# A change to a kernel

A Trainium2 kernel in Tile. Each change is traced through the code before it is run; then its result is given, and at the end why.

## The inputs

From the reference program:

~~~python
D_MODEL = 2048
BATCH = 1
SEQ = 512
DEPTH = 1
MEM_LEN = 256
MIX_W = D_MODEL
LRU_W = MIX_W // 4
LRU_BLOCKS = 4
LRU_CONV = 4
LRU_C = 8.0
ML_W = 3 * MIX_W // 8
ML_HEADS = 4
ML_DH = ML_W // ML_HEADS
ML_QKV_BLOCK = 4
ML_CONV = 4
ML_CHUNK = 128
MO_W = MIX_W - LRU_W - ML_W
MO_HEADS = 6
MO_DH = MO_W // MO_HEADS
MOBA_BLOCK = 256
MOBA_TOPK = 3
MOBA_Q_CHUNK = 16
XA_HEADS = 4
XA_DH = 128
XA_W = XA_HEADS * XA_DH
RMS_EPS = 1e-6
LN_EPS = 1e-5
NEG_INF = -1e30
SPLIT_SIZES = (LRU_W, LRU_W, ML_W, ML_W, ML_W, ML_HEADS, ML_HEADS, MO_W, MO_W, MO_W, MO_W)
IN_COLS = sum(SPLIT_SIZES)
SPLIT_POINTS = tuple(int(v) for v in np.cumsum(SPLIT_SIZES)[:-1])
N_MEM = 256
EPS = 1e-6
NEG = -1e30
POOL_WINDOWS = (2, 4, 8, 16)
POOL_GROUPS = 4
POOL_GW = D_MODEL // 8
POOL_W = POOL_GROUPS * POOL_GW
SWA_CONFIGS = ((128, 1), (512, 4), (2048, 16))
SWA_GROUPS = 3
SWA_HPG = 4
SWA_HEADS = SWA_GROUPS * SWA_HPG
HEAD_DIM = 128
SWA_QKV = SWA_HEADS * HEAD_DIM
BLK = 128
GLA_HEADS = 4
def setup_inputs(seed=0):
    out = dict(first_inputs(seed))
    for name, value in second_inputs(seed + 1).items():
        if name != "x":
            out[name + "_2"] = value
    return out
def setup_inputs(seed=0):
    import zlib
    import numpy as np
    out = dict(_drawn_inputs(seed))
    spreads = {}
    factors = {'lru_ba': 8.0,
     'lru_bx': 8.0,
     'ml_conv_b': 3.846,
     'ml_bi': 8.0,
     'ml_norm_g': 5.972,
     'xa_norm_g': 8.0,
     'mem_norm_g': 8.0,
     'g_mem_2': 8.0,
     'pool_scale_2': 21.849,
     'w_alpha_2': 4.757,
     'b_alpha_2': 8.0,
     'g_gla_2': 8.0,
     'w_br_swa_2': 3.183}
    for name, (base, spread) in spreads.items():
        noise = np.random.default_rng([zlib.crc32(name.encode()), seed]).standard_normal(out[name].shape)
        drawn = base * np.exp(spread * noise) if base else spread * noise
        out[name] = jnp.asarray(drawn.astype(out[name].dtype))
    for name, factor in factors.items():
        out[name] = (out[name] * factor).astype(out[name].dtype)
    return out
~~~

## The kernel

This version passes the check below. Parts that the changes do not touch are left out, as marked.

~~~python
from contextlib import ExitStack
import concourse.bass as bass
import concourse.tile as tile
from concourse import mybir
from concourse.masks import make_identity
from concourse._compat import with_exitstack
F32 = mybir.dt.float32
F32R = mybir.dt.float32r
I32 = mybir.dt.int32
AF = mybir.ActivationFunctionType
ALU = mybir.AluOpType
AX = mybir.AxisListType
P = 128
T = 512
D = 2048
KD = 16
BIG = 1e30
ML_H = 4
ML_DH = 192
MO_H = 6
SWA_HPG = 4
MO_SLOPES = [2.0 ** (-2.0 * (i + 1)) for i in range(4)] + [2.0 ** (-1.0), 2.0 ** (-3.0)]
SWA_SLOPES = [2.0 ** (-8.0 * (i + 1) / 12.0) for i in range(12)]
ISQ128 = 128.0 ** -0.5
PAR = {}
_n = 0
for _name, _c in [("mix_g", 16), ("lru_cw", 16), ("lru_cb", 4), ("lru_ba", 4), ("lru_bx", 4), ("lru_lam", 4),
                  ("ml_cw", 24), ("ml_cb", 6), ("ml_g", 6), ("xa_g", 16), ("mem_g", 16), ("fin_g", 16),
                  ("pre_g", 16), ("post_g", 16), ("mem2_g", 16), ("b_merge", 64), ("pool_s", 8),
                  ("b_alpha", 4), ("g_gla", 8)]:
    PAR[_name] = (_n, _c)
    _n += _c
NPAR = _n
@with_exitstack
def kernel_body(ctx: ExitStack, tc: tile.TileContext, I: dict, out: bass.AP, dbg=None):
    nc = tc.nc
    dbg = dbg or {}
    cst = ctx.enter_context(tc.tile_pool(name="cst", bufs=1))
    wp = ctx.enter_context(tc.tile_pool(name="wp", bufs=2))
    hs = ctx.enter_context(tc.tile_pool(name="hs", bufs=1))
    io = ctx.enter_context(tc.tile_pool(name="io", bufs=2))
    dr = ctx.enter_context(tc.tile_pool(name="dr", bufs=1, space=bass.MemoryType.DRAM))
    lin = ctx.enter_context(tc.tile_pool(name="lin", bufs=3, space=bass.MemoryType.PSUM))
    mx = ctx.enter_context(tc.tile_pool(name="mx", bufs=3, space=bass.MemoryType.PSUM))
    tp = ctx.enter_context(tc.tile_pool(name="tp", bufs=2, space=bass.MemoryType.PSUM))
    LD = nc.sync
    ST = nc.sync
    def mxp():
        return mx.tile([P, T], F32, tag="mx", name="mx")
    def tpp():
        return tp.tile([P, T], F32, tag="tp", name="tp")
    ident = cst.tile([P, P], F32, name="ident")
    make_identity(nc, ident)
    ones = cst.tile([P, P], F32, name="ones")
    nc.vector.memset(ones, 1.0)
    par = cst.tile([P, NPAR], F32, name="par")
    LD.dma_start(par, I["cpar"])
    def pc(name, j=0, n=1):
        o = PAR[name][0] + j
        return par[:, o:o + n]
    hpar = cst.tile([P, 96], F32, name="hpar")
    HPO = {}
    o = 0
    for name in ("lru_ba", "lru_bx", "b_merge", "pool_s", "ml_g", "g_gla"):
        n = PAR[name][1]
        HPO[name] = o
        nc.vector.tensor_scalar_mul(hpar[:, o:o + n], pc(name, 0, n), 0.5)
        o += n
    gg = cst.tile([P, KD], F32, name="gg")
    nc.vector.tensor_tensor(gg, pc("fin_g", 0, KD), pc("pre_g", 0, KD), op=ALU.mult)
    def hc(name, j):
        return hpar[:, HPO[name] + j:HPO[name] + j + 1]
    dm = cst.tile([P, T], F32, name="dm")
    nc.gpsimd.iota(dm, pattern=[[1, T]], base=-384, channel_multiplier=-1, allow_small_or_imprecise_dtypes=True)
    dw = cst.tile([P, 256], F32, name="dw")
    nc.gpsimd.tensor_copy(dw, dm[:, 256:512])
    nc.gpsimd.affine_select(dm, dm, pattern=[[-1, T]], compare_op=ALU.is_ge, fill=-BIG, base=384, channel_multiplier=1)
    nc.gpsimd.affine_select(dw, dw, pattern=[[-1, 256]], compare_op=ALU.is_ge, fill=-BIG, base=128, channel_multiplier=1)
    nc.gpsimd.affine_select(dw, dw, pattern=[[1, 256]], compare_op=ALU.is_ge, fill=-BIG, base=0, channel_multiplier=-1)
    d32 = cst.tile([P, P], F32, name="d32")
    nc.gpsimd.affine_select(d32.rearrange("p (a b) -> p a b", b=32),
                            dm[:, 384:512].rearrange("p (a b) -> p a b", b=32),
                            pattern=[[32, 4], [0, 32]], compare_op=ALU.is_ge, fill=-BIG, base=31,
                            channel_multiplier=-1)
    def reset_mask(pool, tag, parts, chunk, bufs=1):
        t = pool.tile([P, T], F32, tag=tag, name=f"r{chunk}", bufs=bufs)[:parts]
        nc.gpsimd.memset(t, 1.0)
        nc.gpsimd.memset(t.rearrange("p (a b) -> p a b", b=chunk)[:, :, 0:1], 0.0)
        return t
    def split_tiles():
        return (wp.tile([P, 1024], F32R, tag="whi", name="whi", bufs=2),
                wp.tile([P, 1024], F32R, tag="wlo", name="wlo", bufs=2))
    def split_w(src, n):
        hi, lo = split_tiles()
        split_to(hi[:, :n], lo[:, :n], src)
        return hi, lo
    def load_w(src):
        raw = wp.tile([P, 2048], F32, tag="raw", name="raw", bufs=3)
        LD.dma_start(raw[:, :src.shape[1]], src)
        return raw
    def split_to(hi, lo, src):
        nc.scalar.copy(hi, src)
        nc.vector.tensor_tensor(lo, src, hi.bitcast(F32), op=ALU.subtract)
    class Plain:
        def __init__(self, tiles, per=4):
            self.t, self.per = tiles, per
        def hi(self, kt):
            return self.t[kt // self.per][:, 0, kt % self.per]
        def lo(self, kt):
            return self.t[kt // self.per][:, 1, kt % self.per]
    def slot(i, shape, dt=F32, name="sl"):
        return hs.tile(shape, dt, tag=f"s{i}", name=f"{name}{i}")
    def plain(slots):
        return Plain([slot(i, [P, 2, 4, T], F32R, "h") if isinstance(i, int) else i for i in slots])
    def mm3(ps, whi, wlo, H, kt, first, last):
        nc.tensor.matmul(ps, whi, H.hi(kt), start=first, stop=False)
        nc.tensor.matmul(ps, whi, H.lo(kt), start=False, stop=False)
        nc.tensor.matmul(ps, wlo, H.hi(kt), start=False, stop=last)
    def linp():
        return lin.tile([P, T], F32, tag="lin", name="lin")
    def proj_T(units, nk, H, evac):
        ct = 0
        ps = None
        for u in units:
            raw = load_w(u)
            for hf in range(2):
                whi, wlo = split_w(raw[:, hf * 1024:(hf + 1) * 1024], 1024)
                for b in range(8):
                    kt = (hf * 8 + b) % nk
                    if kt == 0:
                        ps = linp()
                    s = slice(b * P, (b + 1) * P)
                    mm3(ps, whi[:, s], wlo[:, s], H, kt, kt == 0, kt == nk - 1)
                    if kt == nk - 1:
                        evac(ct, ps)
                        ct += 1
    def proj_K(units, H, k0, nk, evac):
        for ct in range(units.shape[0]):
            raw = load_w(units[ct])
            ps = linp()
            i = 0
            while i < nk:
                n = min(nk - i, (nk + 1) // 2 if nk > 8 else nk)
                whi, wlo = split_w(raw[:, i * P:(i + n) * P], n * P)
                for b in range(n):
                    s = slice(b * P, (b + 1) * P)
                    mm3(ps, whi[:, s], wlo[:, s], H, k0 + i + b, i + b == 0, i + b == nk - 1)
                i += n
            evac(ct, ps)
    SM = ("a", "b", "s2", "s1", "s4", "s3", "d")
    HSRC = {"s1": ("c", "d", ALU.add), "s2": ("s1", "a", ALU.subtract), "s3": ("a", "c", ALU.subtract),
            "s4": ("b", "s2", ALU.subtract)}
    WSRC = {"a": "11", "b": "21", "s2": "t2", "s3": "t3", "s1": "t1", "s4": "22", "d": "t4"}
    WSUM = {"t1": ("12", "11"), "t2": ("22", "t1"), "t3": ("22", "12"), "t4": ("21", "t2")}
    MDST = {"a": (("11", None), ("21", None)), "b": (("11", "11"),), "s2": (("21", "21"),), "s1": (("22", "21"),),
            "s4": (("12", "22"),), "s3": (("21", "21"), ("22", "22")), "d": (("21", "21"),)}
    class Combos:
        def __init__(self):
            self.t = {m: slot(i, [P, 2, 8, 256], F32R, "c") for i, m in enumerate(SM)}
        def fill(self, part, m):
            for v in ("s1", "s2") if m == "s2" else (m,):
                if v in HSRC and (v, m) != ("s1", "s1"):
                    x, y, op = HSRC[v]
                    for kg in range(2):
                        eng = nc.gpsimd if kg else nc.vector
                        eng.tensor_tensor(part[v][kg], part[x][kg], part[y][kg], op=op)
            for kg in range(2):
                ks = slice(4 * kg, 4 * kg + 4)
                split_to(self.t[m][:, 0, ks], self.t[m][:, 1, ks], part[m][kg])
        def put(self, k, h1, h2, buf):
            part = {"a": h1[:, :256], "c": h1[:, 256:], "b": h2[:, :256], "d": h2[:, 256:]}
            for m, (x, y, op) in HSRC.items():
                part[m] = buf()
                nc.gpsimd.tensor_tensor(part[m], part[x], part[y], op=op)
            return [(self.t[m][:, 0, k], self.t[m][:, 1, k], part[m]) for m in SM]
        @staticmethod
        def scale(xs, g, rb, kgs):
            for kg in kgs:
                for j in range(4):
                    x, gc = xs[kg][:, j], g(4 * kg + j)
                    if j % 2:
                        nc.vector.scalar_tensor_tensor(x, x, gc, rb, op0=ALU.mult, op1=ALU.mult)
                    else:
                        nc.scalar.activation(x, x, AF.Copy, scale=gc)
                        eng = nc.gpsimd if j else nc.vector
                        eng.tensor_tensor(x, x, rb, op=ALU.mult)
    def proj_S(units, C, fns, lead=None):
        for pr in range(0, len(units), 2):
            r1, r2 = load_w(units[pr]), load_w(units[pr + 1])
            part = {"11": r1[:, :1024], "21": r1[:, 1024:], "12": r2[:, :1024], "22": r2[:, 1024:]}
            ct = [ev_tile() for _ in range(2)]
            cc = {f"{t + 1}{j + 1}": fns[pr + j].half(ct[j], t) for j in range(2) for t in range(2)}
            f1, f2 = fns[pr].src, fns[pr + 1].src
            for m in SM:
                if lead:
                    lead(m)
                v = WSRC[m]
                for nm in ("t1", "t2") if m == "s2" else (v,):
                    if nm in WSUM and nm not in part:
                        x, y = WSUM[nm]
                        part[nm] = part[y] if nm == "t4" else wp.tile([P, 1024], F32, tag="ws", name="ws")
                        nc.gpsimd.tensor_tensor(part[nm], part[x], part[y], op=ALU.subtract)
                whi, wlo = split_w(part[v], 1024)
                ps = linp()[:, :256]
                h = C.t[m]
                for k in range(8):
                    s = slice(k * P, (k + 1) * P)
                    nc.tensor.matmul(ps, whi[:, s], h[:, 0, k], start=(k == 0), stop=False)
                    nc.tensor.matmul(ps, whi[:, s], h[:, 1, k], start=False, stop=False)
                    nc.tensor.matmul(ps, wlo[:, s], h[:, 0, k], start=False, stop=(k == 7))
                for o, x in MDST[m]:
                    p = f1(ps) if o in ("11", "21") else f2(ps)
                    if x is None:
                        nc.scalar.copy(cc[o], p)
                    else:
                        nc.vector.tensor_tensor(cc[o], cc[x], p, op=ALU.add)
            for j in range(2):
                fns[pr + j].finish(ct[j])
    def narrow(raw, n, C, scratch):
        def pack(src, i):
            t = scratch(i, [P, 8, 2 * n], F32R)
            split_to(t[:, :, :n], t[:, :, n:], src)
            return t
        w1, w2 = raw[:, 0:8], raw[:, 8:16]
        df = scratch(3, [P, 8, n], F32)
        nc.vector.tensor_tensor(df, w2, w1, op=ALU.subtract)
        p1, p2, p3 = pack(w1, 0), pack(w2, 1), pack(df, 2)
        ps = linp()
        for t, terms in enumerate((((p1, "a"), (p2, "b")), ((p1, "s1"), (p3, "d")))):
            i = 0
            for pk, m in terms:
                for k in range(8):
                    for q in range(2):
                        nc.tensor.matmul(ps[:2 * n, t * 256:(t + 1) * 256], pk[:, k], C.t[m][:, q, k],
                                         start=(i == 0), stop=(i == 31))
                        i += 1
        return ps[:2 * n]
    def sub(units, a, b):
        return [units[i] for i in range(a, b)]
    scr = {}
    def spill(name, src, view=None):
        d = dr.tile([src.shape[0], T], F32, tag=name, name=name)
        scr[name] = d
        ST.dma_start(d, src)
        if name in dbg:
            nc.gpsimd.dma_start(dbg[name], src)
    def ev_tile():
        return io.tile([P, T], F32, tag="ev", name="ev", bufs=4)
    flip = [0]
    def copy_any(dst, src):
        flip[0] ^= 1
        if flip[0]:
            nc.scalar.copy(dst, src)
        else:
            nc.vector.tensor_copy(dst, src)
    rr = None
    def rescale(t):
        if rr is not None:
            nc.vector.tensor_tensor(t, t, rr, op=ALU.mult)
    def rescale_perm(t, perm):
        if rr is not None:
            tv = t if perm is None else t.rearrange("p (c l) -> p c l", c=perm)
            rv = rr if perm is None else rr.rearrange("p (l c) -> p c l", c=perm)
            nc.vector.tensor_tensor(tv, tv, rv, op=ALU.mult)
    class Raw:
        def __init__(self, name, perm=None):
            self.name, self.perm = name, perm
        def half(self, t, i):
            if self.perm is None:
                return t[:, i * 256:(i + 1) * 256]
            n = 256 // self.perm
            return t.rearrange("p (c l) -> p c l", c=self.perm)[:, :, i * n:(i + 1) * n]
        def src(self, ps):
            return ps if self.perm is None else ps.rearrange("p (l c) -> p c l", c=self.perm)
        def finish(self, t):
            rescale_perm(t, self.perm)
            spill(self.name, t)
    class Silu2(Raw):
        def finish(self, t):
            rescale(t)
            th = io.tile([P, T], F32, tag="th", name="th")
            nc.scalar.activation(th, t, AF.Tanh, scale=0.5)
            nc.vector.scalar_tensor_tensor(t, th, 1.0, t, op0=ALU.add, op1=ALU.mult)
            spill(self.name, t)
    class Tanh(Raw):
        def __init__(self, name, bias):
            super().__init__(name)
            self.bias = bias
        def finish(self, t):
            rescale(t)
            nc.scalar.activation(t, t, AF.Tanh, scale=0.5, bias=self.bias)
            spill(self.name, t)
    def ld_stage(src, n=T):
        t = io.tile([P, T], F32, tag="st", name="st")
        LD.dma_start(t[:, :n], src)
        return t
    def ld_mix(src, parts=P):
        t = mp.tile([P, T], F32, tag="mst", name="mst", bufs=2)[:parts]
        LD.dma_start(t, src)
        return t
    def y_tile():
        return mp.tile([P, T], F32, tag="yo", name="yo", bufs=2)
    class Sq:
        def __init__(self, pool, n=T, tag="acc", bufs=2, eng=None):
            self.n, self.c, self.late = n, 0, None
            self.eng = [eng] if eng else [nc.vector, nc.gpsimd]
            self.a = [pool.tile([P, T], F32, tag=tag, name="acc", bufs=bufs)[:, :n] for _ in self.eng]
        def flush(self):
            if self.late:
                k, q = self.late
                self.eng[k].tensor_tensor(self.a[k], self.a[k], q, op=ALU.add)
                self.late = None
        def add(self, src, scale=1.0, eng=None, late=False):
            self.flush()
            k = self.c % len(self.eng)
            if self.c < len(self.eng):
                nc.scalar.activation(self.a[k], src, AF.Square, scale=scale)
            else:
                q = io.tile([P, T], F32, tag="th", name="sq")[:, :self.n]
                if eng:
                    eng.tensor_tensor(q, src, src, op=ALU.mult)
                else:
                    nc.scalar.activation(q, src, AF.Square, scale=scale)
                self.late = k, q
                if not late:
                    self.flush()
            self.c += 1
        def mean_sq(self, dst_ps, col):
            self.flush()
            m = len(self.a)
            for i in range(self.n // P):
                for k in range(m):
                    nc.tensor.matmul(dst_ps[:, col + i:col + i + 1], self.a[k][:, i * P:(i + 1) * P], ones[:, 0:1],
                                     start=(k == 0), stop=(k == m - 1))
    def rsqrt(r, x, t, n, scale, bias):
        nc.vector.tensor_scalar(t, x, scale, bias, op0=ALU.mult, op1=ALU.add)
        nc.scalar.activation(r, t, AF.Sqrt)
        nc.vector.reciprocal(r, r)
        nc.vector.scalar_tensor_tensor(t, t, -0.5, r, op0=ALU.mult, op1=ALU.mult)
        nc.vector.tensor_tensor(t, t, r, op=ALU.mult)
        nc.vector.scalar_tensor_tensor(r, t, 1.5, r, op0=ALU.add, op1=ALU.mult)
    def rstd_of(ms_ps, col, nt):
        r = io.tile([P, 8], F32, tag="rst", name="rst", bufs=4)
        rsqrt(r[:, 4:4 + nt], ms_ps[:, col:col + nt], r[:, :nt], nt, 1.0 / D, 1e-6)
        return r[:, 4:4 + nt]
    def bcast_cols(cols, nt, pool, tag, bufs=1):
        pb = mxp()
        for i in range(nt):
            dg = io.tile([P, P], F32, tag="dg", name="dg", bufs=2)
            nc.vector.tensor_scalar_mul(dg, ident, cols[:, i:i + 1])
            nc.tensor.matmul(pb[:, i * P:(i + 1) * P], ones, dg, start=True, stop=True)
        rb = pool.tile([P, nt * P], F32, tag=tag, name="rb", bufs=bufs)
        nc.scalar.copy(rb, pb[:, :nt * P])
        return rb
    def load_H(H, names):
        for kt, nm in enumerate(names):
            s = ld_stage(scr[nm])
            split_to(H.hi(kt), H.lo(kt), s)
    class MemKV:
        def __init__(self, src, g, wk_units, wv_units, pre):
            self.src, self.g, self.units, self.pre = src, g, (wk_units, wv_units), pre
            self.d = [dr.tile([P, 1024], F32, tag=f"{pre}{k}", name=f"{pre}{k}") for k in range(2)]
        def unit(self, kind, u, pv, buf):
            if kind == 0 and u == 0:
                self.sq = Sq(io, 256, "ev", 4)
            mraw = load_w(self.src[:, 4 * u:4 * u + 4].rearrange("p a b -> p (a b)"))
            raw = load_w(self.units[kind][u])
            for hf in range(2):
                ab = []
                for b in range(2):
                    x = mraw[:, (2 * hf + b) * 256:(2 * hf + b + 1) * 256]
                    gc = pc(self.g, 4 * u + 2 * hf + b)
                    t = buf(2 * hf + b, F32R).rearrange("p (a b) -> p a b", a=2)
                    mhi, mlo = t[:, 0], t[:, 1]
                    ab.append((mhi, mlo))
                    nc.scalar.activation(mhi, x, AF.Copy, scale=gc)
                    nc.vector.scalar_tensor_tensor(mlo, x, gc, mhi.bitcast(F32), op0=ALU.mult, op1=ALU.subtract)
                    if kind == 0:
                        self.sq.add(x)
                whi, wlo = split_w(raw[:, hf * 1024:(hf + 1) * 1024], 1024)
                for b, (mhi, mlo) in enumerate(ab):
                    kt = 4 * u + 2 * hf + b
                    s = slice(b * T, (b + 1) * T)
                    for r in range(2):
                        rs = slice(r * P, (r + 1) * P)
                        nc.tensor.matmul(pv[r], mhi[:, rs], whi[:, s], start=(kt == 0), stop=False)
                        nc.tensor.matmul(pv[r], mhi[:, rs], wlo[:, s], start=False, stop=False)
                        nc.tensor.matmul(pv[r], mlo[:, rs], whi[:, s], start=False, stop=(kt == KD - 1))
        def finish(self, kind, pv):
            if kind == 0:
                ms = tpp()
                self.sq.mean_sq(ms, 0)
                self.rs = cst.tile([P, 2], F32, tag="mrs", name="mrs")
                nc.vector.tensor_copy(self.rs, rstd_of(ms, 0, 2))
            d = self.d[kind]
            for r in range(2):
                t = io.tile([P, T], F32, tag="th", name="kvt")
                nc.scalar.activation(t, pv[r], AF.Copy, scale=self.rs[:, r:r + 1])
                if kind == 0:
                    pt = tpp()
                    for h in range(4):
                        nc.tensor.transpose(pt[:, h * P:(h + 1) * P], t[:, h * P:(h + 1) * P], ident)
                    nc.scalar.copy(t, pt)
                    ST.dma_start(d.rearrange("p (h b) -> p h b", h=4)[:, :, r * P:(r + 1) * P], t.rearrange("p (h b) -> p h b", h=4))
                else:
                    ST.dma_start(d[:, r * T:(r + 1) * T], t)
        def part(self, kind, buf, ps=linp):
            pv = [ps() for _ in range(2)]
            for u in range(4):
                self.unit(kind, u, pv, buf)
            self.finish(kind, pv)
    def ld_kv(pool, kv):
        kT = pool.tile([P, 4, 256], F32, tag="x4a", name="akT")
        LD.dma_start(kT.rearrange("p a b -> p (a b)"), kv[0])
        vN = [ld_stage(kv[1][:, r * T:(r + 1) * T]) for r in range(2)]
        return kT, vN
    S0 = ExitStack()
    kp_ = S0.enter_context(tc.tile_pool(name="kp0", bufs=1))
    xs = [kp_.tile([P, 4, T], F32, name=f"xc{i}") for i in range(2)]
    xl = slot(6, [P, 8, T], name="xl")
    xs += [xl[:, 0:4], xl[:, 4:8]]
    cs = slot(5, [P, 4, 4, 256], name="cs")
    halves = lambda c, t: [xs[c + i][:, :, t * 256:(t + 1) * 256] for i in range(2)]
    part = {"a": halves(0, 0), "c": halves(0, 1), "b": halves(2, 0), "d": halves(2, 1), "s1": [cs[:, 0], cs[:, 1]],
            "s2": [cs[:, 2], cs[:, 3]], "s3": halves(0, 0), "s4": [cs[:, 2], cs[:, 3]]}
    sq = Sq(io, T, "ev", 4)
    for i in range(8):
        j = 2 * (i % 2)
        LD.dma_start(xs[i // 2][:, j:j + 2], I["xT"][:, 2 * i:2 * i + 2])
        for k in range(2):
            sq.add(xs[i // 2][:, j + k], eng=nc.vector if i % 2 and k else None)
    ms = tpp()
    sq.mean_sq(ms, 0)
    rb = bcast_cols(rstd_of(ms, 0, 4), 4, io, "ev", 4)
    C = Combos()
    def lead(m):
        if m in ("a", "b"):
            C.scale(xs, lambda kt: pc("mix_g", kt), rb, (0, 1) if m == "a" else (2, 3))
        if m == "d":
            for i in range(2):
                dc = xs[i][:, :, 256:]
                (nc.gpsimd.tensor_copy if i else nc.scalar.copy)(dc, part["d"][i])
            part["d"] = halves(0, 1)
        C.fill(part, m)
    mkv = MemKV(I["memT"], "mem_g", I["xa_wk"], I["xa_wv"], "xkv")
    mkv.part(0, lambda i, dt: kp_.tile([P, T], dt, tag="kv", name="kv"))
    wl1 = I["w_in"]
    proj_S(sub(wl1, 0, 2), C, [Raw("mo_q0"), Raw("mo_k0")], lead)
    S0.close()
    PA = ExitStack()
    mp = PA.enter_context(tc.tile_pool(name="mp", bufs=1))
    def log1p_exp_neg_abs(u, a, z):
        nc.vector.scalar_tensor_tensor(a, z, -1.0, z, op0=ALU.mult, op1=ALU.max)
        nc.scalar.activation(a, a, AF.Exp, scale=-1.0)
        nc.vector.tensor_scalar_add(u, a, 1.0)
        nc.vector.scalar_tensor_tensor(a, u, -1.0, a, op0=ALU.add, op1=ALU.subtract)
        nc.scalar.activation(u, u, AF.Ln)
        nc.vector.tensor_tensor(u, u, a, op=ALU.subtract)
    XW = T + 3
    def mtile(tag, shape=None, name=None, bufs=1):
        return mp.tile(shape or [P, XW], F32, tag=tag, name=name or tag, bufs=bufs)
    def mlstm_gates():
        row = lambda tag: mtile(tag)[0:4, :T]
        ig, z, lf, b, e, tmp = (row(t) for t in ("oq", "ok", "ovN", "opT", "osc0", "osc1"))
        M = cst.tile([P, T], F32, tag="rr", name="mM")[0:4]
        gb = mp.tile([4, 2], F32, name="gb")
        LD.dma_start(gb, I["ml_b"])
        for j, (t, o) in enumerate(((ig, 0), (z, 4))):
            lo = ld_mix(scr["ml_if"][8 + o:12 + o], 4)
            LD.dma_start(t, scr["ml_if"][o:o + 4])
            nc.vector.scalar_tensor_tensor(t, t, gb[:, j:j + 1], lo, op0=ALU.add, op1=ALU.add)
        log1p_exp_neg_abs(lf, tmp, z)
        nc.vector.scalar_tensor_tensor(lf, z, 0.0, lf, op0=ALU.min, op1=ALU.subtract)
        r128 = reset_mask(mp, "mst", 4, P, 2)
        nc.vector.tensor_tensor_scan(b, r128, lf, 0.0, op0=ALU.mult, op1=ALU.add)
        nc.vector.tensor_tensor(e, ig, b, op=ALU.subtract)
        sint, wt = lf, z
        mprev = mp.tile([4, 8], F32, name="mprev")
        nc.vector.memset(mprev[:, 0:1], 0.0)
        for c in range(4):
            s = slice(c * P, (c + 1) * P)
            nc.vector.tensor_tensor_scan(M[:, s], e[:, s], e[:, s], mprev[:, c:c + 1], op0=ALU.max, op1=ALU.max)
            nc.scalar.activation(sint[:, s], M[:, s], AF.Exp, scale=-1.0, bias=mprev[:, c:c + 1])
            if c < 3:
                last = slice(c * P + P - 1, c * P + P)
                nc.vector.tensor_tensor(mprev[:, c + 1:c + 2], M[:, last], b[:, last], op=ALU.add)
                nc.vector.tensor_scalar_mul(mprev[:, 4 + c:5 + c], M[:, last], -1.0)
                nc.scalar.activation(wt[:, s], e[:, s], AF.Exp, bias=mprev[:, 4 + c:5 + c])
        emm = ig
        nc.vector.tensor_tensor(emm, b, M, op=ALU.add)
        nc.scalar.activation(emm, emm, AF.Exp, scale=-1.0)
        ct = tpp()
        for c in range(4):
            s = slice(c * P, (c + 1) * P)
            for q, src in enumerate((e, sint, emm, wt)):
                if q == 3 and c == 3:
                    continue
                nc.tensor.transpose(ct[:, (c * 4 + q) * 4:(c * 4 + q) * 4 + 4], src[:, s], ident[0:4, 0:4])
        col = mp.tile([P, 4, 4, 4], F32, name="mcol")
        colf = col.rearrange("p c q h -> p (c q h)")
        nc.vector.tensor_copy(colf[:, 0:60], ct[:, 0:60])
        wk = mp.tile([P, 3, 4], F32, name="mwk")
        nc.vector.tensor_scalar_mul(wk, col[:, 0:3, 3, :], float(ML_DH) ** -0.5)
        so = tpp()
        sd = mp.tile([4, 3, 4], F32, name="msd")
        for c in range(3):
            nc.vector.tensor_scalar_mul(sd[:, c], ident[0:4, 0:4], sint[:, c * P + P - 1:c * P + P])
            nc.tensor.matmul(so[:, c * 4:c * 4 + 4], ones[0:4], sd[:, c], start=True, stop=True)
        sold = mp.tile([P, 3, 4], F32, name="msold")
        nc.vector.tensor_copy(sold.rearrange("p c h -> p (c h)"), so[:, 0:12])
        return dict(col=col, wk=wk, sold=sold, M=M)
    def to_N(src, dst):
        pt = tpp()
        for c in range(4):
            nc.tensor.transpose(pt[:, c * P:(c + 1) * P], src[:, c * P:(c + 1) * P], ident)
        nc.scalar.copy(dst, pt)
        return dst.rearrange("p (a b) -> p a b", a=4)
    def moba_head(h):
        qT, kT = mtile("oq")[:, :T], mtile("ok")[:, :T]
        LD.dma_start(qT, scr[f"mo_q{h}"])
        LD.dma_start(kT, scr[f"mo_k{h}"])
        vN = to_N(ld_mix(scr[f"mo_v{h}"]), mtile("ovN")[:, :T])
        po = mxp()
        for i in range(4):
            n = (i + 1) * P
            sp = mxp()
            nc.tensor.matmul(sp[:, :n], qT[:, i * P:(i + 1) * P], kT[:, :n], start=True, stop=True)
            sc = mtile(f"osc{i % 2}")
            nc.vector.scalar_tensor_tensor(sc[:, :n], dm[:, 384 - i * P:T], MO_SLOPES[h] / ISQ128, sp[:, :n], op0=ALU.mult, op1=ALU.add)
            m = mp.tile([P, 4], F32, tag="om", name="om", bufs=2)
            nc.vector.reduce_max(m[:, 0:1], sc[:, :n], axis=AX.X)
            nc.vector.tensor_scalar_mul(m[:, 1:2], m[:, 0:1], -ISQ128)
            nc.scalar.activation(sc[:, :n], sc[:, :n], AF.Exp, scale=ISQ128, bias=m[:, 1:2], accum_out=m[:, 2:3])
            nc.vector.reciprocal(m[:, 3:4], m[:, 2:3])
            nc.vector.tensor_scalar_mul(sc[:, :n], sc[:, :n], m[:, 3:4])
            pt = tpp()
            for j in range(i + 1):
                nc.tensor.transpose(pt[:, j * P:(j + 1) * P], sc[:, j * P:(j + 1) * P], ident)
            pT = mtile("opT")
            nc.scalar.copy(pT[:, :n], pt[:, :n])
            for j in range(i + 1):
                nc.tensor.matmul(po[:, i * P:(i + 1) * P], vN[:, j], pT[:, j * P:(j + 1) * P], start=(j == 0), stop=(j == i))
        z = ld_mix(scr[f"mo_z{h}"])
        y = y_tile()
        nc.vector.scalar_tensor_tensor(y, po, 0.5, z, op0=ALU.mult, op1=ALU.mult)
        spill(f"y_mo{h}", y)
    for h in range(MO_H):
        f = [Raw(f"mo_q{h}"), Raw(f"mo_k{h}"), Raw(f"mo_v{h}"), Silu2(f"mo_z{h}")]
        i = 0 if h else 2
        proj_S(sub(wl1, 4 * h + i, 4 * h + 4), C, f[i:])
        if h:
            moba_head(h - 1)
        else:
            graw = mtile("ok", [P, KD, 8])
            LD.dma_start(graw, I["w_if"])
            gps = narrow(graw, 8, C, lambda i, sh, dt: mp.tile(sh, dt, tag=("osc0", "osc1", "opT", "ovN", "oq")[i], name="nw"))
            gsb = y_tile()[:16]
            nc.vector.tensor_copy(gsb, gps)
            spill("ml_if", gsb)
            G = mlstm_gates()
    proj_S(sub(wl1, 24, 32), C, [Raw(f"lru_x{j}") for j in range(4)] + [Silu2(f"lru_z{j}") for j in range(4)])
    moba_head(MO_H - 1)
    lc = mp.tile([P, 3, 4], F32, name="lc")
    nc.vector.tensor_scalar_mul(lc[:, 0], pc("lru_lam", 0, 4), -1.0)
    log1p_exp_neg_abs(lc[:, 1], lc[:, 2], lc[:, 0])
    nc.vector.scalar_tensor_tensor(lc[:, 1], lc[:, 0], 0.0, lc[:, 1], op0=ALU.max, op1=ALU.add)
    nc.vector.tensor_scalar_mul(lc[:, 0], lc[:, 1], -4.0)
    nc.vector.tensor_scalar_mul(lc[:, 1], lc[:, 1], 4.0)
    def lru_tile(g):
        wa, wx = mtile("bdm", [P, P]), mtile("cmask", [P, P])
        LD.dma_start(wa, I["lru_w"][:, 0, g])
        LD.dma_start(wx, I["lru_w"][:, 1, g])
        xt = mtile("oq")
        nc.vector.memset(xt[:, 0:3], 0.0)
        LD.dma_start(xt[:, 3:XW], scr[f"lru_x{g}"])
        xc, tr, ti, a, a2 = (mtile(t)[:, :T] for t in ("ok", "ovN", "opT", "osc0", "osc1"))
        cw = PAR["lru_cw"][0] + 4 * g
        nc.scalar.activation(xc, xt[:, 3:XW], AF.Identity, scale=par[:, cw + 3:cw + 4], bias=pc("lru_cb", g))
        for r in range(3):
            nc.vector.scalar_tensor_tensor(xc, xt[:, r:r + T], par[:, cw + r:cw + r + 1], xc, op0=ALU.mult, op1=ALU.add)
        pr = mxp()
        nc.tensor.matmul(pr, wa, xc, start=True, stop=True)
        pi = mxp()
        nc.tensor.matmul(pi, wx, xc, start=True, stop=True)
        nc.scalar.activation(tr, pr, AF.Tanh, scale=0.5, bias=hc("lru_ba", g))
        nc.scalar.activation(ti, pi, AF.Tanh, scale=0.5, bias=hc("lru_bx", g))
        nc.scalar.activation(a, tr, AF.Exp, scale=lc[:, 0, g:g + 1], bias=lc[:, 0, g:g + 1])
        nc.scalar.activation(tr, tr, AF.Tanh, scale=lc[:, 1, g:g + 1], bias=lc[:, 1, g:g + 1])
        nc.scalar.activation(a2, a, AF.Square)
        nc.vector.scalar_tensor_tensor(a2, a2, 1.0, tr, op0=ALU.add, op1=ALU.mult)
        r = xt[:, :T]
        nc.vector.tensor_scalar_max(a2, a2, 1e-36)
        nc.scalar.activation(r, a2, AF.Ln)
        nc.scalar.activation(r, r, AF.Exp, scale=-0.5)
        nc.scalar.activation(tr, r, AF.Square)
        nc.gpsimd.tensor_tensor(r, r, a2, op=ALU.mult)
        nc.vector.tensor_tensor(tr, tr, a2, op=ALU.mult)
        nc.vector.tensor_scalar(tr, tr, -1.0, 3.0, op0=ALU.mult, op1=ALU.add)
        nc.vector.tensor_tensor(a2, r, tr, op=ALU.mult)
        nc.vector.scalar_tensor_tensor(ti, ti, 1.0, xc, op0=ALU.add, op1=ALU.mult)
        nc.vector.tensor_tensor(ti, ti, a2, op=ALU.mult)
        nc.vector.tensor_tensor_scan(xc, a, ti, 0.0, op0=ALU.mult, op1=ALU.add)
        z = ld_mix(scr[f"lru_z{g}"])
# ... lines 604 to 610 left out
    bdm = mtile("bdm", [P, P])
# ... lines 612 to 617 left out
    bw = mp.tile([P, 3, 6, 4], F32, name="bw")
    LD.dma_start(bw, I["ml_qkv"])
    cmask = mtile("cmask", [P, P])
    nc.gpsimd.memset(cmask, 0.0)
    nc.gpsimd.affine_select(cmask, cmask, pattern=[[1, P]], compare_op=ALU.is_ge, fill=BIG, base=0, channel_multiplier=-1)
    def mlstm_pair(p, G):
        col, wk, sold, M = G["col"], G["wk"], G["sold"], G["M"]
        X = slot(4, [P, 4096], name="mX")
        Y = slot(5, [P, 4096], name="mY")
        Z = slot(6, [P, 4096], name="mZ")
# ... lines 628 to 647 left out
        for j in range(3):
# ... lines 649 to 668 left out
            if j < 2:
                nc.scalar.copy(vN[:, :, j, 0:128], pv)
            else:
                for hh in range(2):
                    nc.scalar.copy(vN[:, :, hh, 128:192], pv[:, :, hh * 64:(hh + 1) * 64])
            kp = tpp()
            for c in range(3):
# ... lines 676 to 691 left out
        for hh in range(2):
# ... lines 693 to 695 left out
            sel = mp.tile([4, P], F32, tag="msel", name="msel")
# ... lines 697 to 758 left out
    H = plain([0, 1, 2, 3])
    def take(names, k0):
        for i, nm in enumerate(names):
            t = ld_stage(scr[nm])
            split_to(H.hi(k0 + i), H.lo(k0 + i), t)
    take([f"y_lru{j}" for j in range(4)] + [f"y_mo{j}" for j in range(6)], 0)
    def ev_x1a(ct, ps):
        s = ld_stage(I["xT"][:, ct])
        t = ev_tile()
        nc.vector.tensor_tensor(t, ps, s, op=ALU.add)
        spill(f"x1a_{ct}", t)
    proj_K(I["w_out_a"], H, 0, 10, ev_x1a)
    mkv.part(1, lambda i, dt: mp.tile([P, T], dt, tag=("oq", "ok", "ovN", "opT")[i], name="kv"))
# ... lines 772 to 774 left out
    PB = ExitStack()
    xp = PB.enter_context(tc.tile_pool(name="xp", bufs=1))
    HX = plain([0, 1, 4, 5])
    sq = Sq(xp)
    def ev_x1(ct, ps):
        s = ld_stage(scr[f"x1a_{ct}"])
        t = ev_tile()
        nc.vector.tensor_tensor(t, ps, s, op=ALU.add)
        sq.add(t)
        g = pc("xa_g", ct)
        nc.scalar.activation(HX.hi(ct), t, AF.Copy, scale=g)
        nc.vector.scalar_tensor_tensor(HX.lo(ct), t, g, HX.hi(ct).bitcast(F32), op0=ALU.mult, op1=ALU.subtract)
        spill(f"x1_{ct}", t)
# ... lines 788 to 790 left out
    rx = cst.tile([P, 4], F32, name="rx")
# ... lines 792 to 801 left out
    HO = plain([xp.tile([P, 2, 4, T], F32R, name="ho")])
    def att_mem_head(q, kT, vN, h, pT, e, done):
        po = mxp()
        for i2 in range(2):
# ... lines 806 to 810 left out
            m = io.tile([P, 4, 2], F32, tag="am", name="am")
# ... lines 812 to 835 left out
    for kind in range(2):
        mkv.part(kind, lambda i, dt: mv2[:, i])
    nkv = mkv.d
    s1 = Sq(xp, T, "acc", 2, nc.vector)
    s2 = Sq(xp, T, "acc", 2, nc.gpsimd)
    C = Combos()
    pair, jobs = [None], []
    sums, nsum = wp.tile([P, 2048], F32, tag="raw", name="hsum", bufs=3), [0]
    def sum_buf():
        nsum[0] = (nsum[0] + 1) % 8
        return sums[:, nsum[0] * 256:(nsum[0] + 1) * 256]
    def ev_x2(i, ps):
        ct = i // 2 + 8 * (i % 2)
        s1.flush()
        s2.flush()
        s = ld_stage(scr[f"x1_{ct}"])
        t = ev_tile()
        nc.vector.tensor_tensor(t, ps, s, op=ALU.add)
        s1.add(t, late=True)
        s2.add(t, scale=pc("fin_g", ct), late=True)
        spill(f"x2_{ct}", t)
        if i % 2 == 0:
            pair[0] = wp.tile([P, 1024], F32, tag="ws", name="hn")
# ... lines 859 to 868 left out
    ms = tpp()
    s1.mean_sq(ms, 0)
    s2.mean_sq(ms, 4)
    r1 = rstd_of(ms, 0, 4)
    m2 = io.tile([P, 8], F32, tag="rst", name="rst2", bufs=4)
# ... lines 874 to 876 left out
    r12 = io.tile([P, 8], F32, tag="rst", name="r12", bufs=4)
# ... lines 878 to 884 left out
    PE_ = ExitStack()
    mp = PE_.enter_context(tc.tile_pool(name="mp2", bufs=1))
    wl2 = I["w_in_2"]
    u0 = 0
    def seg_proj(fns):
        nonlocal u0
        proj_S(sub(wl2, u0, u0 + len(fns)), C, fns)
        u0 += len(fns)
    def m2t(name="m2"):
        return mp.tile([P, T], F32, tag="m2", name=name, bufs=4)
    rcw = mp.tile([P, 16], F32, name="rcw")
    nc.gpsimd.iota(rcw, pattern=[[1, 16]], base=1, channel_multiplier=0, allow_small_or_imprecise_dtypes=True)
    nc.vector.reciprocal(rcw, rcw)
    def pool_group(g):
        w = 2 << g
        wpl = mp.tile([P, 2, 256], F32, tag="x4b", name="pw")
        LD.dma_start(wpl, I["w_pool"][:, g])
        pl = mp.tile([P, 2, T], F32, tag="x4a", name="pp")
# ... lines 903 to 923 left out
    lraw = mp.tile([P, KD, 16], F32, tag="x4a", name="lraw")
    LD.dma_start(lraw, I["w_lr"])
    lps = narrow(lraw, 16, C, lambda i, sh, dt: mp.tile(sh, dt, tag="m2", name="nw", bufs=4))
# ... lines 927 to 934 left out
    def mem_done(h, po):
        z = ld_mix(scr[f"mz{h}"])
        y = y_tile()
        nc.vector.scalar_tensor_tensor(y, po, 0.5, z, op0=ALU.mult, op1=ALU.mult)
        spill(f"y_m{h}", y)
# ... lines 940 to 944 left out
    PERM = {0: None, 1: 4, 2: 16}
# ... lines 946 to 960 left out
    def unperm(g, ap):
        return ap if g == 0 else ap.rearrange("p (l c) -> p c l", c=PERM[g])
    def asperm(g, ap):
        return ap if g == 0 else ap.rearrange("p (c l) -> p c l", c=PERM[g])
    ss = mp.tile([P, 3, 3, 4, 4], F32, name="ss")
    swt = [slot(i, [P, 4096], name="sw") for i in range(2)]
    def p_slice(hh, g, b):
        t = swt[hh // 2][:, 2048 * (hh % 2):]
        if g == 0:
            o = 0 if b == 0 else 128 + 256 * (b - 1)
            return t[:, o:o + (128 if b == 0 else 256)]
        o = 896 + 512 * (g - 1) + 128 * b
        return t[:, o:o + 128]
    def swa_scores(hh):
        for g in range(3):
# ... lines 976 to 998 left out
            nm = io.tile([P, 8], F32, tag="rst", name="wnm", bufs=4)[:, 0:4]
# ... lines 1000 to 1005 left out
    def swa_merge():
# ... lines 1007 to 1009 left out
        la = mp.tile([4, 2, T], F32, tag="x4a", name="wla")
# ... lines 1011 to 1035 left out
    def swa_out(hh):
        acc = m2t("wacc")
        for g in range(3):
            vN = to_N(ld_mix(scr[f"sv{g}{hh}"]), m2t("wvN"))
            po = mxp()
            for b in range(4):
# ... lines 1042 to 1047 left out
                pT = mp.tile([P, 256], F32, tag="x4b" if b % 2 else "x4a", name="wpT")
# ... lines 1049 to 1073 left out
    wl_ = mp.tile([32, 2, T], F32, tag="x4a", name="wal")
# ... lines 1075 to 1077 left out
    def gla_head(h):
        A = slot(0, [P, 8, T], name="gA")
        B = slot(1, [P, 8, T], name="gB")
# ... lines 1081 to 1107 left out
        for b in range(4):
            n = P if b < 3 else 64
            nc.tensor.transpose(kp[:n, b * P:(b + 1) * P], k[:, b * P:b * P + n], ident)
        nc.scalar.copy(kN[:, 0:384], kp[:, 0:384])
        nc.scalar.copy(kN[0:64, 384:512], kp[0:64, 384:512])
        for j in range(2):
            v = ld_mix(scr[f"cv{2 * h + j}"])
# ... lines 1115 to 1124 left out
        S = {0: None}
# ... lines 1126 to 1170 left out
        def ev_branch(ct, ps, i=i, gi=gi):
            g = ld_stage(scr[f"g{gi}_{ct}"])
            if i == 0:
                nc.vector.scalar_tensor_tensor(mg(ct), g, 1.0, ps, op0=ALU.add, op1=ALU.mult)
            else:
                t = ev_tile()
                nc.vector.scalar_tensor_tensor(t, g, 1.0, ps, op0=ALU.add, op1=ALU.mult)
                nc.gpsimd.tensor_tensor(mg(ct), mg(ct), t, op=ALU.add)
        proj_T(sub(I[w], 0, nk), nk, yh, ev_branch)
    FP = ExitStack()
    fp = FP.enter_context(tc.tile_pool(name="fp", bufs=1))
    H = plain([4, 0, 5, 6])
# ... lines 1183 to 1187 left out
    oft = [slot(1, [P, 8, T], name="of"), fp.tile([P, 8, T], F32, name="of2")]
    of = lambda kt: oft[kt // 8][:, kt % 8]
    sq = Sq(fp, T, "acc", 1, nc.vector)
    def ev_o(ct, ps):
        sq.add(ps)
        nc.vector.tensor_scalar_mul(of(ct), ps, pc("post_g", ct))
        t = xmt[ct // 8][:, ct % 8]
        LD.dma_start(t, scr[f"x2_{ct}"])
        nc.vector.scalar_tensor_tensor(t, t, pc("fin_g", ct), rb1, op0=ALU.mult, op1=ALU.mult)
# ... lines 1197 to 1200 left out
    for kt in range(KD):
        eng = nc.gpsimd if kt % 3 == 2 else nc.vector
        o = of(kt)
        eng.tensor_tensor(o, o, rb, op=ALU.mult)
        eng.tensor_tensor(o, o, xmt[kt // 8][:, kt % 8], op=ALU.add)
        LD.dma_start(out[kt * P:(kt + 1) * P, :], o)
    FP.close()
def _layout(inputs):
# ... lines 1209 to 1211 left out
    def blocks(m):
        k, c = m.shape
        nk = k // 128
        cpu = 16 // nk
        u = c // (128 * cpu)
        return np.ascontiguousarray(m.reshape(nk, 128, u, cpu, 128).transpose(2, 1, 3, 0, 4)).reshape(u, 128, 2048)
    def rows_n(m):
        return np.ascontiguousarray(m.reshape(4, 4, 128, 512).transpose(0, 2, 1, 3)).reshape(4, 128, 2048)
    def actT(x):
        n = x.shape[0]
        return np.ascontiguousarray(x.T.reshape(16, 128, n).transpose(1, 0, 2))
    def mlp(off=0):
        s = []
        for p in range(2):
            for h in (2 * p, 2 * p + 1):
                s.append(slice(off + h * 192, off + h * 192 + 128))
            for h in (2 * p, 2 * p + 1):
                s.append(slice(off + h * 192 + 128, off + h * 192 + 192))
        return s
    def ml_order(v):
        return np.concatenate([v[..., s] for s in mlp()], axis=-1)
    o = {}
    o["xT"], o["memT"], o["mem2T"] = actT(a["x"][0]), actT(a["mem"][0]), actT(a["mem_2"][0])
    W = w["w_in"]
# ... lines 1236 to 1244 left out
    tiles = lambda m: np.ascontiguousarray(
        m.reshape(-1, 128, 16, 128).transpose(2, 1, 0, 3)).reshape(16, 128, -1)
# ... lines 1247 to 1251 left out
    W = w["w_in_2"]
# ... lines 1253 to 1294 left out
def kernel(**inputs):
    import numpy as np
    import concourse.bacc as bacc
    from concourse.bass_utils import run_bass_kernel_spmd
    arrays = {f"in_{k}": v for k, v in _layout(inputs).items()}
    nc = bacc.Bacc("TRN2", target_bir_lowering=False, num_devices=1)
    I = {k[3:]: nc.dram_tensor(k, v.shape, mybir.dt.from_np(v.dtype), kind="ExternalInput").ap() for k, v in arrays.items()}
    out = nc.dram_tensor("out_0_dram", (D, T), F32, kind="ExternalOutput").ap()
    with tile.TileContext(nc) as tc:
        kernel_body(tc, I, out)
    r = run_bass_kernel_spmd(nc, [arrays], core_ids=[0])
    return np.ascontiguousarray(np.asarray(r.results[0]["out_0_dram"]).T)[None]
~~~

## The check

Each version is built for the chip and then run in the instruction-level simulator with its race detector on. The run must end, and the outputs must be finite and agree with the reference within bounds. A version can fail by a data race, a semaphore race, a deadlock, NaN or inf, wrong values, a read of memory that it has not written, or a refusal by the build. The simulator fills memory that was never written with NaN and refuses most reads of bytes that still belong to an earlier tile. Tile gives a tile its slot at its first write; tiles of one tag take their slots in the order in which the code first writes them, while other ready work may be reordered; a deadlock over slots is found when the kernel is built.

## Change 1, to the kernel above

~~~diff
--- before.py
+++ after.py
@@ -147,7 +147,7 @@
                     mm3(ps, whi[:, s], wlo[:, s], H, k0 + i + b, i + b == 0, i + b == nk - 1)
                 i += n
             evac(ct, ps)
-    SM = ("a", "b", "s2", "s1", "s4", "s3", "d")
+    SM = ("a", "b", "s2", "s1", "d", "s4", "s3")
     HSRC = {"s1": ("c", "d", ALU.add), "s2": ("s1", "a", ALU.subtract), "s3": ("a", "c", ALU.subtract),
             "s4": ("b", "s2", ALU.subtract)}
     WSRC = {"a": "11", "b": "21", "s2": "t2", "s3": "t3", "s1": "t1", "s4": "22", "d": "t4"}
@@ -158,12 +158,11 @@
         def __init__(self):
             self.t = {m: slot(i, [P, 2, 8, 256], F32R, "c") for i, m in enumerate(SM)}
         def fill(self, part, m):
-            for v in ("s1", "s2") if m == "s2" else (m,):
-                if v in HSRC and (v, m) != ("s1", "s1"):
-                    x, y, op = HSRC[v]
-                    for kg in range(2):
-                        eng = nc.gpsimd if kg else nc.vector
-                        eng.tensor_tensor(part[v][kg], part[x][kg], part[y][kg], op=op)
+            for v in {"s2": ("s1", "s2"), "s4": ("s3", "s4")}.get(m, ()):
+                x, y, op = HSRC[v]
+                for kg in range(2):
+                    eng = nc.gpsimd if kg else nc.vector
+                    eng.tensor_tensor(part[v][kg], part[x][kg], part[y][kg], op=op)
             for kg in range(2):
                 ks = slice(4 * kg, 4 * kg + 4)
                 split_to(self.t[m][:, 0, ks], self.t[m][:, 1, ks], part[m][kg])
@@ -422,7 +421,7 @@
     cs = slot(5, [P, 4, 4, 256], name="cs")
     halves = lambda c, t: [xs[c + i][:, :, t * 256:(t + 1) * 256] for i in range(2)]
     part = {"a": halves(0, 0), "c": halves(0, 1), "b": halves(2, 0), "d": halves(2, 1), "s1": [cs[:, 0], cs[:, 1]],
-            "s2": [cs[:, 2], cs[:, 3]], "s3": halves(0, 0), "s4": [cs[:, 2], cs[:, 3]]}
+            "s2": [cs[:, 2], cs[:, 3]], "s3": halves(0, 0), "s4": halves(0, 1)}
     sq = Sq(io, T, "ev", 4)
     for i in range(8):
         j = 2 * (i % 2)
@@ -436,11 +435,6 @@
     def lead(m):
         if m in ("a", "b"):
             C.scale(xs, lambda kt: pc("mix_g", kt), rb, (0, 1) if m == "a" else (2, 3))
-        if m == "d":
-            for i in range(2):
-                dc = xs[i][:, :, 256:]
-                (nc.gpsimd.tensor_copy if i else nc.scalar.copy)(dc, part["d"][i])
-            part["d"] = halves(0, 1)
         C.fill(part, m)
     mkv = MemKV(I["memT"], "mem_g", I["xa_wk"], I["xa_wv"], "xkv")
     mkv.part(0, lambda i, dt: kp_.tile([P, T], dt, tag="kv", name="kv"))
~~~

### Trace

**Step 1. The hunks.**
- `SM` moves `"d"` from seventh to fifth. `Combos.__init__` numbers slots by `enumerate(SM)`, so the tags become a s0, b s1, s2 s2, s1 s3, d s4, s4 s5, s3 s6. The old map had s4 on s4, s3 on s5 and d on s6.
- `fill` computes s1 and s2 at m = s2, and now s3 and s4 together at m = s4. At the other m it only splits.
- `part["s4"]` moves from `cs[:, 2]`, `cs[:, 3]` (tag s5) to `halves(0, 1)`, which is the right half of `xs[0]` and `xs[1]` in `kp0`.
- `lead` loses the copy of `part["d"]` into `halves(0, 1)` at m = d, along with the rebinding of `part["d"]`.

**Step 2. Does the output algebra survive the new order?** `proj_S` walks `SM` and applies `MDST`. By hand:
- a: cc11 = p, cc21 = p.
- b: cc11 += p.
- s2: cc21 += p.
- s1: cc22 = cc21 + p, where cc21 holds a + s2.
- d: cc21 += p.
- s4: cc12 = cc22 + p, where cc22 holds a + s2 + s1.
- s3: cc21 += p and cc22 += p.

Two orders matter. cc22 must copy cc21 before d or s3 touches it, and s1 is fourth, ahead of both. cc12 must copy cc22 before s3 adds to it, and s4 is sixth while s3 is seventh. The final sums are 11 = a+b, 21 = a+s2+d+s3, 22 = a+s2+s1+s3 and 12 = a+s2+s1+s4. These hold the same terms as the old order; only the rounding order of 21 differs.

**Step 3. Do the weight sums survive?** At s2, t1 = 12 − 11 and t2 = 22 − t1 take the two `ws` buffers. At s1, `t1` is already in `part` and is split. At d, `part["t4"] = part["t2"]`, and 21 − t2 is written in place; t2's last reader as t2 is the split at s2, earlier in the code. At s4, `"22"` is a raw half. At s3, t3 = 22 − 12 asks for a third `ws` tile. With `bufs=2` it needs one buffer back, and t1's last reader is the split at s1, two places earlier.

Could t3 have needed the old t2 that t4 overwrites? `"t3": ("22", "12")` does not name it. In the next pair t1' needs t2/t4's buffer, last read at d, which is complete in code before it. No wait points forward.

**Step 4. `fill` by hand, the data.** After `scale` at m = a (kg 0, 1) and m = b (kg 2, 3), all four quarters are scaled.
- m = a: `.get` gives `()`; `halves(0, 0)` is split into s0.
- m = b: `halves(2, 0)` is split into s1.
- m = s2: s1 = c + d goes to `cs[:, 0:2]`, and s2 = s1 − a goes to `cs[:, 2:4]`. Here a is still intact in `halves(0, 0)`. s2 is split into tag s2.
- m = s1: `cs[:, 0]` and `cs[:, 1]`, written one m earlier, are split into s3.
- m = d: `halves(2, 1)` of `xl`, scaled and never overwritten, is split into s4.
- m = s4: s3 = a − c goes in place over a, then s4 = b − s2 goes over c. The tuple `("s3", "s4")` puts the read of c before its overwrite.
- m = s3: `halves(0, 0)`, which now holds s3, is split into s6.

Does s4 still find s2 intact? Nothing now writes `cs[:, 2:4]` after m = s2. Does any later m read a or c raw? a's uses are its split, s2 and s3; c's are s1 and s3. All of them precede the overwrites.

**Step 5. Are the overwrites ordered across engines?** For kg 0 both subtractions run on `nc.vector`, for kg 1 both on `nc.gpsimd`. The s4 write over `xs[kg][:, :, 256:]` must follow the s3 read and the s1 read of c. These are accesses to tracked pool tiles `xc0` and `xc1`, so Tile records the write-after-read edges; the a split on ScalarE and VectorE is likewise tracked against the s3 write. In-place s3 has output equal to its first input element for element, so no shifted overlap arises on VectorE's ports. The Trainium skill's SBUF page says a VectorE op with two SBUF inputs and a GpSimd op reading SBUF contend for the shared pair; this is a delay, not a hazard. All operands start at partition 0, so the quadrant hang in the VectorE page cannot arise.

**Step 6. Can the new slot map deadlock?** Tags s0 to s6 have one buffer each in `hs`, and tag s5 is first held by `cs`, tag s6 by `xl`. A combination tile on those tags can be written only when the earlier tile has no accessor left.
- `t["d"]` on s4: no printed tile used s4 before the first `Combos`. It can be written while `xl` is being read, which is why the removed copy was needed only for the old d on s6.
- `t["s4"]` on s5: its first write is `nc.scalar.copy` of kg 0 in the split. The last accessors of `cs` are the two subtractions b − s2, both issued before the split loop starts. The split itself reads `halves(0, 1)` in `kp0`, not `cs`. Had `part["s4"]` stayed in `cs`, the copy would have waited on its own source; the third hunk closes that.
- - `t["s3"]` on s6: the accessors of `xl` are the input DMAs, the `sq.add` reads, the scales, the b split, s1 = c + d, the d split and b − s2. All come before m = s3, and its split reads `halves(0, 0)` of `xc0` and `xc1`.

Each release points backward in code. `cs` is first written at m = s2, before `t["s4"]`, and `xl` at the input DMAs, before `t["s3"]`, so the first-write order per tag also agrees.

**Step 7. Shapes and legality.** `part["s4"][kg]` is [128, 4, 256] with row step 512; `xs[2 + kg][:, :, :256]` and `cs[:, 2 + kg]` are also [128, 4, 256]. The split target `t[m][:, 0, ks]` is [128, 4, 256]. All are F32 in SBUF, legal for GpSimd. No allocation grows.

**Step 8. Other users of `SM` and the slots.** `narrow` reads a, b, s1 and d by name, in the first `Combos` after a full `proj_S` has written them. `mlstm_pair` takes tags 4, 5 and 6 for `mX`, `mY`, `mZ` after the last `proj_S` of the first `Combos`, so renumbering is harmless. The second `Combos` is fed by `put`, which computes s1, s2, s3, s4 in `HSRC` order into separate `buf()` pieces and returns triples in `SM` order, with list position j still on slot j. h1's and h2's halves are not overwritten by `put`. How `ev_x2` spends the triples is partly left out; the count stays seven, and no printed line indexes a triple by position.

**Step 9. The `ev` and PSUM tiles.** s1 remains the first writer of the second `ct` tile, so the `ev` first-write order is unchanged. Each m still opens one `linp()` and runs 24 matmuls. Nothing waits on the removed copies apart from the d split, which now reads `xl` directly.

**Step 10. Forecast.** No fault was found. The riskiest new access is the first write of `t["s4"]` into tag s5 over `cs`; it is closed by `"s4": halves(0, 1)` together with the `fill` loop that finishes b − s2 for both kg before the split. The remaining doubt is the hidden part of `ev_x2`, where s3 and s4 move one job later. A pass is forecast.

Verdict before the run: it passes the check (chance of passing: 90 in 100).

### Result

The version passed the check.

## Why change 1 passed

A near version deadlocked:

~~~text
DeadlockException: Deadlock detected!
Tile c5_210 (needed by I-700, InstTensorCopy from kernel.py::102) is waiting for a slot of tag 's5' of pool 'hs' (bufs=1); all of that tag's slots are held by cs5_119.
Tile mX4_7231 (needed by I-7235, InstMemset from kernel.py::640) is waiting for a slot of tag 's4' of pool 'hs' (bufs=1); all of that tag's slots are held by c4_209.
Tile mZ6_7233 (needed by I-7234, InstMemset from kernel.py::639) is waiting for a slot of tag 's6' of pool 'hs' (bufs=1); all of that tag's slots are held by c6_211.
[cut]
~~~

From that version to this one:

~~~diff
--- before.py
+++ after.py
@@ -159,10 +159,9 @@
             self.t = {m: slot(i, [P, 2, 8, 256], F32R, "c") for i, m in enumerate(SM)}
         def fill(self, part, m):
-            for v in ("s1", "s2") if m == "s2" else (m,):
-                if v in HSRC and (v, m) != ("s1", "s1"):
-                    x, y, op = HSRC[v]
-                    for kg in range(2):
-                        eng = nc.gpsimd if kg else nc.vector
-                        eng.tensor_tensor(part[v][kg], part[x][kg], part[y][kg], op=op)
+            for v in {"s2": ("s1", "s2"), "s4": ("s3", "s4")}.get(m, ()):
+                x, y, op = HSRC[v]
+                for kg in range(2):
+                    eng = nc.gpsimd if kg else nc.vector
+                    eng.tensor_tensor(part[v][kg], part[x][kg], part[y][kg], op=op)
             for kg in range(2):
                 ks = slice(4 * kg, 4 * kg + 4)
@@ -423,5 +422,5 @@
     halves = lambda c, t: [xs[c + i][:, :, t * 256:(t + 1) * 256] for i in range(2)]
     part = {"a": halves(0, 0), "c": halves(0, 1), "b": halves(2, 0), "d": halves(2, 1), "s1": [cs[:, 0], cs[:, 1]],
-            "s2": [cs[:, 2], cs[:, 3]], "s3": halves(0, 0), "s4": [cs[:, 2], cs[:, 3]]}
+            "s2": [cs[:, 2], cs[:, 3]], "s3": halves(0, 0), "s4": halves(0, 1)}
     sq = Sq(io, T, "ev", 4)
     for i in range(8):
~~~

The new order puts `t["s4"]` on tag s5, where `cs` already sits with one buffer. This is where the change could most easily have broken. The split of `part["s4"]` must not read `cs`, because the first write of the s4 tile needs the slot that `cs` holds. `"s4": halves(0, 1)` keeps that right: s4 goes into `xc0` and `xc1`, and the last reads of `cs` are the subtractions b − s2, which `fill` issues before its split loop.

That place holds c, which s3 = a − c still needs. `"s4": ("s3", "s4")` therefore computes s3 first. With the old `fill`, s4 would have overwritten c before s3 read it (not run).

The near version kept `"s4": [cs[:, 2], cs[:, 3]]`. Its message fits: `c5_210`, needed by I-700 (an InstTensorCopy from kernel.py::102, which by the line numbers of the diff is `nc.scalar.copy(hi, src)` in `split_to`), waits for tag `s5`, held by `cs5_119`. The copy waits on its own source. The `mX4_7231` and `mZ6_7233` lines are likely consequences: `c4_209` and `c6_211` cannot be released while the projection is stuck.

In the kernel before the change, s3 sat on s5 and was split from `halves(0, 0)`, while s4 sat on the unused s4, so neither copy read its own slot's holder. That a slot is taken at first write comes from the stated rules of the check; that it stays held until the tile's last access is not stated there, but the message fits it.

On a chip. No chip run of this version is shown, and a pass in the simulator leaves that open.

The trace in hindsight. The forecast was right. Step 6 decided it: it named the self-wait that would follow if `part["s4"]` stayed in `cs`, and the near version's message bears this out. Step 4 closed the data side by showing s3 reads c before s4 overwrites it.

Step 3 is false in "the split at s1, two places earlier": in the new `SM`, s1 is fourth and s3 seventh, so it is three places. Its "t2's last reader as t2 is the split at s2" is false too: the in-place subtraction 21 − t2 at d reads t2 after that. The conclusion about the `ws` buffers stands, since that read is still before t1'.

Step 7's "All are F32 in SBUF" is false for the split target: `Combos` makes its tiles F32R. They are written by `split_to` on ScalarE and VectorE, not by GpSimd, so the step's conclusion stands.

Step 8's "after the last `proj_S` of the first `Combos`" and its claim about triples rest partly on left-out lines, as does the doubt about `ev_x2` in step 10. The pass settles these doubts for the check.

To carry over. When a reorder renumbers single-buffer tags, check for each new tile whether the source of its first write still lies in the tile holding that tag. If the source is moved onto another operand's storage, check that every remaining read of that operand comes before the overwrite.
